# A change to a kernel

A Trainium2 kernel in Tile. Each change is traced through the code before it is run; then its result is given, and at the end why.

## The inputs

From the reference program:

~~~python
D_MODEL = 2048
BATCH = 1
SEQ = 512
DEPTH = 2
DEC_BATCH = 8
DEC_SEQ = 8
PAST_LEN = 4096
PAGE_SIZE = 128
D_MIX = D_MODEL
POOL_WIDTH = D_MIX // 2
POOL_WINDOWS = (2, 4, 8, 16)
POOL_GROUPS = len(POOL_WINDOWS)
POOL_GROUP_DIM = POOL_WIDTH // POOL_GROUPS
POOL_BUF = max(POOL_WINDOWS) - 1
RET_WIDTH = D_MIX - POOL_WIDTH
RET_HEADS = 4
RET_DK = RET_WIDTH // RET_HEADS
RET_DV = RET_WIDTH // RET_HEADS
RET_CHUNK = 128
ROPE_BASE = 10000.0
PLE_DIM = 256
EPS = 1e-6
SPLITS = (POOL_WIDTH, 2 * POOL_WIDTH, 2 * POOL_WIDTH + RET_HEADS * RET_DK,
          2 * POOL_WIDTH + 2 * RET_HEADS * RET_DK, 2 * POOL_WIDTH + 2 * RET_HEADS * RET_DK + RET_WIDTH)
IN_COLS = 2 * POOL_WIDTH + 2 * RET_HEADS * RET_DK + 2 * RET_WIDTH
kernel_name = "hybrid_pool_retention_decoder_step"
_drawn_inputs = setup_inputs
def setup_inputs(seed: int = 0) -> dict:
    key = jax.random.key(seed)
    ks = jax.random.split(key, 20)
    f32 = jnp.float32
    nrm = lambda k, shape, s: jax.random.normal(k, shape, f32) * s
    return {
        "x_prompt": nrm(ks[0], (BATCH, SEQ, D_MODEL), 1.0),
        "x_sample": nrm(ks[1], (DEC_BATCH, DEC_SEQ, D_MODEL), 1.0),
        "state_ret": nrm(ks[2], (DEPTH, DEC_BATCH, RET_HEADS, RET_DK, RET_DV), 0.5),
        "state_pool": nrm(ks[3], (DEPTH, DEC_BATCH, POOL_BUF, POOL_WIDTH), 1.0),
        "p_prompt": nrm(ks[4], (DEPTH, BATCH, SEQ, PLE_DIM), 1.0),
        "p_sample": nrm(ks[5], (DEPTH, DEC_BATCH, DEC_SEQ, PLE_DIM), 1.0),
        "w_in": nrm(ks[6], (DEPTH, D_MODEL, IN_COLS), D_MODEL ** -0.5),
        "w_pool": nrm(ks[7], (DEPTH, POOL_GROUPS, POOL_GROUP_DIM, POOL_GROUP_DIM), POOL_GROUP_DIM ** -0.5),
        "pool_scale": 1.0 + nrm(ks[8], (DEPTH, POOL_WIDTH), 0.02),
        "w_out": nrm(ks[9], (DEPTH, D_MIX, D_MODEL), D_MIX ** -0.5),
        "pre_g": 1.0 + nrm(ks[10], (DEPTH, D_MODEL), 0.02),
        "post_g": 1.0 + nrm(ks[11], (DEPTH, D_MODEL), 0.02),
        "w_ple": nrm(ks[12], (DEPTH, PLE_DIM, D_MODEL), PLE_DIM ** -0.5),
        "ple_g": 1.0 + nrm(ks[13], (DEPTH, D_MODEL), 0.02),
        "w_ple_gate": nrm(ks[14], (DEPTH, D_MODEL, D_MODEL), D_MODEL ** -0.5),
        "b_ple_gate": nrm(ks[15], (DEPTH, D_MODEL), 0.02),
    }
def setup_inputs(seed=0):
    import zlib
    import numpy as np
    out = dict(_drawn_inputs(seed))
    spreads = {}
    factors = {'pool_scale': 12.669, 'post_g': 7.836, 'ple_g': 15.225, 'b_ple_gate': 8.0}
    for name, (base, spread) in spreads.items():
        noise = np.random.default_rng([zlib.crc32(name.encode()), seed]).standard_normal(out[name].shape)
        drawn = base * np.exp(spread * noise) if base else spread * noise
        out[name] = __import__('jax').numpy.asarray(drawn.astype(out[name].dtype))
    for name, factor in factors.items():
        out[name] = (out[name] * factor).astype(out[name].dtype)
    return out
~~~

## The kernel

This version passes the check below. Parts that the changes do not touch are left out, as marked.

~~~python
from contextlib import ExitStack
import concourse.bass as bass
import concourse.tile as tile
from concourse import mybir
from concourse._compat import with_exitstack
F32 = mybir.dt.float32
F32R = mybir.dt.float32r
I32 = mybir.dt.int32
AF = mybir.ActivationFunctionType
ALU = mybir.AluOpType
PSUM = bass.MemoryType.PSUM
P = 128
L = 2
KT = 16
NP = 512
NB = 8
NS = 8
NT = NP + NB * NS
HN = NT // 2
NH = 4
DK = 256
WINDOWS = (2, 4, 8, 16)
BUF = 15
SEG = BUF + NS
EW = BUF + NP + NB * SEG
EPS = 1e-6
HB = 32
def half(ap, h):
    return ap[:, h * HN:(h + 1) * HN]
@with_exitstack
def decoder_kernel(ctx: ExitStack, tc: tile.TileContext, a, decay8):
    nc = tc.nc
    sb = ctx.enter_context(tc.tile_pool(name="sb", bufs=1))
    ps = ctx.enter_context(tc.tile_pool(name="ps", bufs=2, space=PSUM))
    BUFS = {"raw": 2, "wh": 4, "wl": 4, "S": 4, "long": 5, "tmp": 6, "d": 5, "part": 4, "x": 4, "u": 6, "g": 2, "smp": 2, "es": 2}
    def buf(tag, shape=(P, NT), dt=F32):
        return sb.tile(list(shape), dt, tag=tag, name=tag, bufs=BUFS.get(tag, 1))
    def slot(i, shape=(P, NT), dt=F32):
        return sb.tile(list(shape), dt, tag=f"m{i}", name=f"m{i}", bufs=1)
    class Ring:
        def __init__(self, first, n):
            self.first, self.n, self.i = first, n, 0
        def tile(self, shape=(P, NT), dt=F32):
            t = slot(self.first + self.i, shape, dt)
            self.i = (self.i + 1) % self.n
            return t
    def tmp():
        return buf("tmp")
    def load_const(name, shape):
        t = sb.tile(shape, F32, name="c_" + name)
        nc.sync.dma_start(out=t, in_=a[name])
        return t
    ones = sb.tile([P, P], F32, name="ones")
    nc.vector.memset(ones, 1.0)
    def dram(name, n=KT):
        return [tc.dram_tile([P, NT], F32, name=f"{name}{i}") for i in range(n)]
    x_dram, m_dram = dram("x"), [dram(f"m{l}") for l in range(L)]
    ple_dram = [dram(f"ple{l}") for l in range(L)]
    gate_dram = [dram(f"gate{l}") for l in range(L)]
    proj_dram = [dram(f"proj{l}", 48) for l in range(L)]
    def split(hi, lo, src, scale=None):
        if scale is None:
            nc.scalar.copy(hi, src)
            nc.vector.tensor_tensor(out=lo, in0=src, in1=hi.bitcast(F32), op=ALU.subtract)
        else:
            nc.scalar.activation(hi, src, AF.Copy, scale=scale)
            nc.vector.scalar_tensor_tensor(
                out=lo, in0=src, scalar=scale, in1=hi.bitcast(F32), op0=ALU.mult, op1=ALU.subtract
            )
    def load_weights(src):
        raw = buf("raw", (P, 16, P))
        nc.sync.dma_start(out=raw, in_=src)
        return raw
    def split_part(src):
        hi = buf("wh", (P, 4, P), F32R)
        lo = buf("wl", (P, 4, P), F32R)
        split(hi, lo, src)
        return hi, lo
    def split_weights(raw, first, n):
        parts = [split_part(raw[:, c:c + 4]) for c in range(first, first + n, 4)]
        return [(parts[k // 4][0][:, k % 4], parts[k // 4][1][:, k % 4]) for k in range(n)]
    def mm3(out, wh, wl, xh, xl, start, stop, **kw):
        nc.tensor.matmul(out, wh, xh, start=start, stop=False, **kw)
        nc.tensor.matmul(out, wh, xl, start=False, stop=False, **kw)
        nc.tensor.matmul(out, wl, xh, start=False, stop=stop, **kw)
    def acc_tile():
        return ps.tile([P, 512], F32, tag="acc", name="acc", bufs=4)
    def mix_tile():
        return ps.tile([P, 512], F32, tag="po", name="po", bufs=2)
    def bank(shape):
        return ps.tile(list(shape), F32, tag="pb", name="pb", bufs=2)
    def gemm(w, xs, new=acc_tile):
        acc = [new()[:, :HN] for _ in range(2)]
        n = len(w)
        for i, ((wh, wl), (xh, xl)) in enumerate(zip(w, xs)):
            for passno, (u, v) in enumerate(((wh, xh), (wh, xl), (wl, xh))):
                for h in range(2):
                    nc.tensor.matmul(
                        acc[h], u, v[:, h * HN:(h + 1) * HN],
                        start=(i == 0 and passno == 0), stop=(i == n - 1 and passno == 2),
                    )
        return acc
    def operand_set():
        return {n: [] for n in ("b11", "t1", "t2", "t3", "t4", "b21", "b22")}
    def operands(xs, pairs=range(4), ops=None):
        ops = operand_set() if ops is None else ops
        for j in pairs:
            x1, x2 = xs(2 * j), xs(2 * j + 1)
            b11, b12 = x1[:, :HN], x1[:, HN:]
            b21, b22 = x2[:, :HN], x2[:, HN:]
            o = slot(j, (P, 2, HN), F32R)
            split(o[:, 0], o[:, 1], b11)
            ops["b11"].append((o[:, 0], o[:, 1]))
            t12 = tmp()
            nc.vector.tensor_tensor(out=t12[:, :HN], in0=b12, in1=b11, op=ALU.subtract)
            nc.vector.tensor_tensor(out=t12[:, HN:], in0=b22, in1=t12[:, :HN], op=ALU.subtract)
            t34 = tmp()
            nc.vector.tensor_tensor(out=t34[:, :HN], in0=b22, in1=b12, op=ALU.subtract)
            nc.vector.tensor_tensor(out=t34[:, HN:], in0=b21, in1=t12[:, HN:], op=ALU.subtract)
            for base, src, n1, n2 in ((4, t12, "t1", "t2"), (12, t34, "t3", "t4"), (20, x2, "b21", "b22")):
                hi, lo = slot(base + 2 * j, (P, NT), F32R), slot(base + 2 * j + 1, (P, NT), F32R)
                split(hi, lo, src)
                ops[n1].append((hi[:, :HN], lo[:, :HN]))
                ops[n2].append((hi[:, HN:], lo[:, HN:]))
        return ops
    def unit(raw, ops, d0, d1, first):
        a11, a12, a21, a22 = (raw[:, 4 * i:4 * i + 4] for i in range(4))
        def combine(x, y, op, eng):
            s = buf("S", (P, 4, P))
            eng.tensor_tensor(out=s, in0=x, in1=y, op=op)
            return s
        def product(out, w, xs, start):
            wh, wl = split_part(w)
            for j, (xh, xl) in enumerate(xs):
                mm3(out, wh[:, j], wl[:, j], xh, xl, start and j == 0, j == 3, skip_group_check=True)
        def put(dst, src):
            if first:
                nc.scalar.copy(dst, src)
            else:
                nc.vector.tensor_tensor(out=dst, in0=dst, in1=src, op=ALU.add)
        def add(dst, src):
            nc.vector.tensor_tensor(out=dst, in0=dst, in1=src, op=ALU.add)
        p, q = acc_tile()[:, :HN], acc_tile()[:, :HN]
        c11, c12, c21, c22 = d0[:, :HN], d0[:, HN:], d1[:, :HN], d1[:, HN:]
        s1 = combine(a21, a22, ALU.add, nc.gpsimd)
        product(p, a11, ops["b11"], True)
        put(c11, p)
        yield
        product(q, s1, ops["t1"], True)
        s2 = combine(s1, a11, ALU.subtract, nc.vector)
        s4 = combine(a12, s2, ALU.subtract, nc.vector)
        product(p, s2, ops["t2"], False)
        put(c12, p)
        s3 = combine(a11, a21, ALU.subtract, nc.gpsimd)
        r = bank((P, HN))
        product(r, a12, ops["b21"], True)
        add(c11, r)
        product(p, s3, ops["t3"], False)
        put(c22, p)
        add(c22, q)
        yield
        product(p, a22, ops["t4"], False)
        put(c21, p)
        product(q, s4, ops["b22"], False)
        add(c12, q)
    def run_units(units):
        prev = None
        for u in units:
            next(u)
            if prev:
                next(prev, None)
            next(u)
            prev = u
        next(prev, None)
    def bcast_sum(src):
        t = [mix_tile()[:, :HN] for _ in range(2)]
        for h in range(2):
            nc.tensor.matmul(t[h], ones, half(src, h), start=True, stop=True)
        return t
    def rsqrt(out, sums, n):
        v, t = tmp(), tmp()
        for h in range(2):
            nc.vector.tensor_scalar(half(v, h), sums[h], 1.0 / n, EPS, op0=ALU.mult, op1=ALU.add)
        nc.vector.tensor_scalar(out.bitcast(I32), v.bitcast(I32), 1, None, op0=ALU.logical_shift_right)
        nc.vector.tensor_scalar(out.bitcast(I32), out.bitcast(I32), -1.0, float(0x5F3759DF), op0=ALU.mult, op1=ALU.add)
        for _ in range(3):
            nc.vector.scalar_tensor_tensor(out=t, in0=out, scalar=-0.5, in1=out, op0=ALU.mult, op1=ALU.mult)
            nc.vector.tensor_tensor(out=t, in0=t, in1=v, op=ALU.mult)
            nc.vector.scalar_tensor_tensor(out=out, in0=t, scalar=1.5, in1=out, op0=ALU.add, op1=ALU.mult)
    def square(out, src):
        if isinstance(src, list):
            for h in range(2):
                nc.scalar.activation(half(out, h), src[h], AF.Square)
        else:
            nc.scalar.activation(out, src, AF.Square)
    def square_into(acc, src, first):
        if first:
            square(acc, src)
        else:
            sq = tmp()
            square(sq, src)
            nc.gpsimd.tensor_tensor(out=acc, in0=acc, in1=sq, op=ALU.add)
    vec = {n: load_const(n, [P, L, KT]) for n in ("pre_g", "post_g", "ple_g", "b_gate")}
    vec["pool_scale"] = load_const("pool_scale", [P, L, 8])
    consts = {}
    def load_tables():
        consts["ident"] = load_const("ident", [P, P])
        consts["kdec"] = load_const("kdec", [P, NH, 4])
        consts["qdec_s"] = load_const("qdec_s", [P, NH, NS])
        consts["kdec_s"] = load_const("kdec_s", [P, NH, NS])
        consts["mask_s"] = load_const("mask_s", [64, NH, 64])
        consts["invcnt"] = load_const("invcnt", [P, 4, 16])
    def retention_state(l, h, s0_ring, qrep, kst, vst, po_s):
        for b in range(NB):
            bg, r = divmod(b, 4)
            rows = slice(32 * r, 32 * r + 32)
            s0 = s0_ring.tile((P, 2, DK))
# ... lines 218 to 221 left out
            for dt in range(2):
                nc.tensor.matmul(sp[:, dt], kst[rows, bg, dt * P:(dt + 1) * P], vst[rows, bg], start=True, stop=True)
            nc.vector.scalar_tensor_tensor(out=s0, in0=s0, scalar=decay8[h], in1=sp, op0=ALU.mult, op1=ALU.add)
            nc.sync.dma_start(out=a["new_ret_s"][l, b, h].rearrange("(t p) e -> p t e", p=P), in_=s0)
    pairs = []
    for h in range(NH):
        pairs += [8 + h, 12 + h, 16 + h, 20 + h]
    groups = (3, 2, 1, 0)
    for g in groups:
        pairs += [g, 4 + g]
    def in_first(l, raws):
        ss = buf("long") if l == 0 else stats["ss"]
        def xs(k):
            t = buf("x")
            nc.sync.dma_start(out=t, in_=a["x"][:, k] if l == 0 else x_dram[k])
            if l == 0:
                square_into(ss, t, k == 0)
            nc.scalar.activation(t, t, AF.Copy, scale=vec["pre_g"][:, l, k:k + 1])
            return t
        def rest():
            r2 = []
            for k in range(8, KT):
                t = buf("x")
                nc.sync.dma_start(out=t, in_=a["x"][:, k] if l == 0 else x_dram[k])
                if l == 0:
                    square_into(ss, t, False)
                i = 28 + 2 * (k - 8)
                hi, lo = slot(i, (P, NT), F32R), slot(i + 1, (P, NT), F32R)
                split(hi, lo, t, scale=vec["pre_g"][:, l, k:k + 1])
                r2.append((hi, lo))
            rB = buf("long")
            rsqrt(rB, bcast_sum(ss), KT * P)
            cos, sin = buf("long"), buf("long")
            nc.sync.dma_start(out=cos, in_=a["cos"])
            nc.sync.dma_start(out=sin, in_=a["sin"])
            nc.vector.tensor_tensor(out=cos, in0=cos, in1=rB, op=ALU.mult)
            nc.vector.tensor_tensor(out=sin, in0=sin, in1=rB, op=ALU.mult)
            return r2, rB, cos, sin
        ops = operands(xs)
        out = []
        keys = [("in1", p) for p in pairs] + [("in2", p) for p in pairs[:2]]
        def step(i, pr):
            fetch(l, raws, keys[i:i + 2])
            d = buf("d"), buf("d")
            yield from unit(raws.pop(("in1", pr)), ops, d[0], d[1], True)
            fetch(l, raws, keys[i + 2:i + 3])
            for c in range(2):
                nc.sync.dma_start(out=proj_dram[l][2 * pr + c], in_=d[c])
            if i == 3 and l == 0:
                load_tables()
            if i == 15:
                out.append(rest())
        run_units(step(i, pr) for i, pr in enumerate(pairs))
        return out[0]
    def fetch(l, raws, keys):
        for key in keys:
            if key not in raws:
                src = {"in1": "w_in1", "in2": "w_in2", "out": "w_out", "gate": "w_gate"}[key[0]]
                ap = a[src][l]
                for i in key[1:]:
                    ap = ap[i]
                raws[key] = load_weights(ap)
    def in_phase(l, raws, r2, rB, cos, sin):
        b_ring, st_ring, rot_ring, s0_ring = Ring(0, 12), Ring(12, 4), Ring(16, 8), Ring(24, 4)
        def columns(pr):
            keys = [("in2", p) for p in pairs] + [("out", 0, 0), ("out", 0, 1)]
            i = keys.index(("in2", pr))
            raw = raws.pop(("in2", pr))
            for c in range(2):
                t = buf("part")
                nc.sync.dma_start(out=t, in_=proj_dram[l][2 * pr + c])
                w = split_weights(raw, 8 * c, 8)
                if c == 1:
                    fetch(l, raws, keys[i + 1:i + 3])
                acc = gemm(w, r2)
                for h in range(2):
                    nc.vector.tensor_tensor(out=half(t, h), in0=acc[h], in1=half(t, h), op=ALU.add)
                yield t
        def rotary(pr):
            x = [rot_ring.tile() for _ in range(2)]
            u = [buf("d") for _ in range(2)]
            for i, t in enumerate(columns(pr)):
                nc.vector.tensor_tensor(out=x[i], in0=t, in1=cos, op=ALU.mult)
                nc.vector.tensor_tensor(out=u[i], in0=t, in1=sin, op=ALU.mult)
            nc.gpsimd.tensor_tensor(out=x[0], in0=x[0], in1=u[1], op=ALU.subtract)
            nc.gpsimd.tensor_tensor(out=x[1], in0=x[1], in1=u[0], op=ALU.add)
            return x
        def silu_gates(pr):
            for t in columns(pr):
                g, sg = buf("g"), buf("d")
                nc.vector.tensor_tensor(out=g, in0=t, in1=rB, op=ALU.mult)
                nc.scalar.activation(sg, g, AF.Sigmoid)
                nc.gpsimd.tensor_tensor(out=g, in0=g, in1=sg, op=ALU.mult)
                yield g
        def split_prompt(x):
            out = []
            for t in x:
                hi, lo = b_ring.tile((P, NP), F32R), b_ring.tile((P, NP), F32R)
                split(hi, lo, t[:, :NP])
                out.append((hi, lo))
            return out
        def by_batch(t):
            return t.rearrange("p d (b t) -> p (d b) t", t=NS)
        def sample_part(x, name, h):
            t = buf("smp", (P, 2, 64))
            for d in range(2):
                nc.vector.tensor_tensor(
                    out=t[:, d].rearrange("p (b t) -> p b t", t=NS), in0=x[d][:, NP:].rearrange("p (b t) -> p b t", t=NS),
                    in1=consts[name][:, h].unsqueeze(1).broadcast_to([P, NB, NS]), op=ALU.mult,
                )
            return t
# ... lines 333 to 349 left out
        def token_major(x, scale=None):
            out = []
            for j2 in range(2):
                tp = bank((P, 2, DK))
                for j in range(2):
                    for dt in range(2):
                        c = (2 * j2 + j) * P
                        nc.tensor.transpose(tp[:, j, dt * P:(dt + 1) * P], x[dt][:, c:c + P], consts["ident"])
                hi, lo = b_ring.tile((P, 2, DK), F32R), b_ring.tile((P, 2, DK), F32R)
                if scale is None:
                    split(hi, lo, tp)
                else:
                    for j in range(2):
                        jj = 2 * j2 + j
                        split(hi[:, j], lo[:, j], tp[:, j], scale=scale[:, jj:jj + 1])
                out += [(hi[:, j], lo[:, j]) for j in range(2)]
            return out
        def head(h):
# ... lines 368 to 381 left out
            v = [rot_ring.tile() for _ in range(2)]
# ... lines 383 to 395 left out
            for j in range(4):
# ... lines 397 to 405 left out
                sth, stl = st_ring.tile((P, NP), F32R), st_ring.tile((P, NP), F32R)
# ... lines 407 to 410 left out
            o = [rot_ring.tile() for _ in range(2)]
# ... lines 412 to 428 left out
            for e in range(2):
                for bg in range(2):
                    nc.tensor.transpose(pot[:, e, bg], osb[:, bg, e * P:(e + 1) * P], ident)
            for e in range(2):
                os = o[e][:, NP:].rearrange("p (b t) -> p b t", t=NS)
                new = pot[:, e].rearrange("p g (b r t) -> p (g b) r t", r=4, t=NS)[:, :, 0]
                nc.vector.tensor_tensor(out=os, in0=os, in1=new, op=ALU.add)
            sq, sq2 = tmp(), tmp()
            nc.scalar.activation(sq, o[0], AF.Square)
            nc.scalar.activation(sq2, o[1], AF.Square)
            nc.gpsimd.tensor_tensor(out=sq, in0=sq, in1=sq2, op=ALU.add)
            ro = tmp()
            rsqrt(ro, bcast_sum(sq), DK)
            for e in range(2):
                nc.vector.tensor_tensor(out=o[e], in0=o[e], in1=ro, op=ALU.mult)
            kt = token_major(k, scale=consts["kdec"][:, h])
            sf = bank((P, 2, DK))
            for dt in range(2):
                for j in range(4):
                    mm3(sf[:, dt], kt[j][0][:, dt * P:(dt + 1) * P], kt[j][1][:, dt * P:(dt + 1) * P],
                        vt[j][0], vt[j][1], j == 0, j == 3)
            so = s0_ring.tile((P, 2, DK))
# ... lines 451 to 455 left out
        def pool_group(g):
            w = WINDOWS[g]
            npool = buf("np", (P, 2, 9, BUF))
            wraw = buf("u", (P, 2, DK))
            nc.sync.dma_start(out=wraw, in_=a["w_pool"][l, g])
            es = buf("u", (P, 2, NB, SEG))
            nc.sync.dma_start(out=es, in_=a["state_pool"][l, :, 2 * g:2 * g + 2])
            wh, wl = buf("u", (P, 2, DK), F32R), buf("u", (P, 2, DK), F32R)
            split(wh, wl, wraw)
            xs = []
            for i, t in enumerate(columns(g)):
                e = buf("d", (P, BUF + NP))
                nc.vector.memset(e[:, :BUF], 0.0)
                nc.vector.tensor_tensor(out=e[:, BUF:], in0=t[:, :NP], in1=rB[:, :NP], op=ALU.mult)
                nc.vector.tensor_tensor(
                    out=es[:, i, :, BUF:], in0=t[:, NP:].rearrange("p (b s) -> p b s", s=NS),
                    in1=rB[:, NP:].rearrange("p (b s) -> p b s", s=NS), op=ALU.mult,
                )
                nc.scalar.copy(npool[:, i, 0], e[:, NP:NP + BUF])
                nc.scalar.copy(npool[:, i, 1:], es[:, i, :, NS:])
                s, ss, sh = e, es[:, i], 1
                while sh < w:
                    n = tmp()[:, :BUF + NP]
                    m = buf("es", (P, NB, SEG))
                    lo = 2 * sh - 1
                    nc.gpsimd.tensor_tensor(out=n[:, lo:], in0=s[:, lo:], in1=s[:, sh - 1:BUF + NP - sh], op=ALU.add)
                    nc.gpsimd.tensor_tensor(out=m[:, :, lo:], in0=ss[:, :, lo:], in1=ss[:, :, sh - 1:SEG - sh], op=ALU.add)
                    s, ss, sh = n, m, 2 * sh
                p = tmp()
                nc.vector.tensor_tensor(out=p[:, :16], in0=s[:, BUF:BUF + 16], in1=consts["invcnt"][:, g], op=ALU.mult)
                nc.vector.tensor_tensor(out=p[:, :16], in0=p[:, :16], in1=e[:, BUF:BUF + 16], op=ALU.subtract)
                nc.vector.scalar_tensor_tensor(
                    out=p[:, 16:NP], in0=s[:, BUF + 16:], scalar=1.0 / w, in1=e[:, BUF + 16:], op0=ALU.mult, op1=ALU.subtract
                )
                nc.vector.scalar_tensor_tensor(
                    out=p[:, NP:].rearrange("p (b s) -> p b s", s=NS), in0=ss[:, :, BUF:], scalar=1.0 / w,
                    in1=es[:, i, :, BUF:], op0=ALU.mult, op1=ALU.subtract,
                )
                hi, lo = buf("u", (P, NT), F32R), buf("u", (P, NT), F32R)
                split(hi, lo, p)
                xs.append((hi, lo))
            nc.sync.dma_start(out=a["new_pool"][l, :, 2 * g:2 * g + 2], in_=npool)
            for c, gate in enumerate(silu_gates(4 + g)):
                acc = gemm([(wh[:, i, c * P:(c + 1) * P], wl[:, i, c * P:(c + 1) * P]) for i in range(2)], xs, mix_tile)
                kt = 2 * g + c
                y = buf("d")
                for i in range(2):
                    nc.vector.scalar_tensor_tensor(
                        out=half(y, i), in0=acc[i], scalar=vec["pool_scale"][:, l, kt:kt + 1], in1=half(gate, i),
                        op0=ALU.mult, op1=ALU.mult,
                    )
                nc.sync.dma_start(out=m_dram[l][kt], in_=y)
        for h in range(NH):
            head(h)
        out_ops = operand_set()
        for j, g in enumerate(groups):
            pool_group(g)
            operands(mix_loader(l, 8), [j], out_ops)
        return out_ops
    def mix_loader(l, first):
        def xs(k):
            t = buf("x")
            nc.sync.dma_start(out=t, in_=m_dram[l][first + k])
            return t
        return xs
    def out_phase(l, raws, ops_out):
        mo = [None] * KT
        ssm = buf("long")
        keys = [("out", g, p) for g in range(2) for p in range(8)]
        ops = {0: ops_out}
        def out_step(n, g, p):
            cts = (2 * p, 2 * p + 1)
            if g not in ops:
                ops[g] = operands(mix_loader(l, 0))
            fetch(l, raws, keys[n:n + 2])
            if g == 0:
                for ct in cts:
                    mo[ct] = slot(28 + ct)
            yield from unit(raws.pop(keys[n]), ops[g], mo[cts[0]], mo[cts[1]], g == 0)
            fetch(l, raws, keys[n + 2:n + 3])
            if g:
                for ct in cts:
                    square_into(ssm, mo[ct], ct == 0)
        run_units(out_step(n, *key[1:]) for n, key in enumerate(keys))
        rM = buf("long")
        rsqrt(rM, bcast_sum(ssm), KT * P)
        pp = []
        for k in range(2):
            t = buf("x")
            nc.sync.dma_start(out=t, in_=a["p"][l, :, k])
            hi, lo = buf("d", (P, NT), F32R), buf("d", (P, NT), F32R)
            split(hi, lo, t)
            pp.append((hi, lo))
        ssp = buf("long")
        for c8 in range(2):
            raw = load_weights(a["w_ple"][l, :, c8 * 8:(c8 + 1) * 8].rearrange("p c k n -> p (c k) n"))
            w = split_weights(raw, 0, 16)
            for c in range(8):
                ct = c8 * 8 + c
                acc = gemm(w[2 * c:2 * c + 2], pp)
                t = tmp()
                for i in range(2):
                    nc.scalar.activation(half(t, i), acc[i], AF.Copy, scale=vec["ple_g"][:, l, ct:ct + 1])
                square_into(ssp, acc, ct == 0)
                nc.sync.dma_start(out=ple_dram[l][ct], in_=t)
        def residual(first):
            def xs(k):
                kt = first + k
                m = mo[kt]
                xr = buf("x")
                nc.sync.dma_start(out=xr, in_=a["x"][:, kt] if l == 0 else x_dram[kt])
                nc.vector.scalar_tensor_tensor(
                    out=m, in0=m, scalar=vec["post_g"][:, l, kt:kt + 1], in1=rM, op0=ALU.mult, op1=ALU.mult
                )
                nc.gpsimd.tensor_tensor(out=m, in0=m, in1=xr, op=ALU.add)
                return m
            return xs
        if l < L - 1:
            stats["ss"] = buf("long")
        rP = buf("long")
        keys = [("gate", g, p) for g in range(2) for p in range(8)]
        after = [("in1", p) for p in pairs[:2]] if l < L - 1 else []
        gate_ops = {}
        def gate_step(n, g, p):
            cts = (2 * p, 2 * p + 1)
            if g not in gate_ops:
                gate_ops[g] = operands(residual(8 * g))
            fetch(l, raws, keys[n:n + 2])
            d = [buf("part" if g else "d") for ct in cts]
            if g:
                for ct, t in zip(cts, d):
                    nc.sync.dma_start(out=t, in_=gate_dram[l][ct])
            yield from unit(raws.pop(keys[n]), gate_ops[g], d[0], d[1], g == 0)
            if n + 2 < len(keys):
                fetch(l, raws, keys[n + 2:n + 3])
            else:
                fetch(l + 1, raws, after[n + 2 - len(keys):n + 3 - len(keys)])
            for ct, t in zip(cts, d):
                if g:
                    gated(ct, t)
                else:
                    nc.sync.dma_start(out=gate_dram[l][ct], in_=t)
            if n == 1:
                rsqrt(rP, bcast_sum(ssp), KT * P)
        def gated(ct, t):
            nc.scalar.activation(t, t, AF.Sigmoid, bias=vec["b_gate"][:, l, ct:ct + 1])
            pl = buf("x")
            nc.sync.dma_start(out=pl, in_=ple_dram[l][ct])
            nc.vector.tensor_tensor(out=pl, in0=pl, in1=rP, op=ALU.mult)
            nc.vector.tensor_tensor(out=pl, in0=pl, in1=t, op=ALU.mult)
            nc.gpsimd.tensor_tensor(out=mo[ct], in0=mo[ct], in1=pl, op=ALU.add)
            if l == L - 1:
                nc.sync.dma_start(out=a["y"][:, ct], in_=mo[ct])
            else:
                nc.sync.dma_start(out=x_dram[ct], in_=mo[ct])
                square_into(stats["ss"], mo[ct], ct == 0)
        run_units(gate_step(n, *key[1:]) for n, key in enumerate(keys))
    stats = {}
    raws = {("in1", p): load_weights(a["w_in1"][0, p]) for p in pairs[:1]}
    for l in range(L):
        state = in_first(l, raws)
        ops = in_phase(l, raws, *state)
        out_phase(l, raws, ops)
def _tables(np):
    f = np.float32
    half = DK // 2
    inv = (10000.0 ** (-(np.arange(half, dtype=f) / f(half))).astype(np.float64)).astype(f)
    pos = np.concatenate([np.arange(NP), 4096 + np.tile(np.arange(NS), NB)]).astype(f)
    ang = (inv[:, None] * pos[None, :]).astype(np.float64)
    lg = np.log(f(1.0) - f(2.0) ** (f(-5.0) - np.arange(NH, dtype=f))).astype(np.float64)
    sc = DK ** -0.5
    p = np.arange(P)
    d = (np.arange(640) - P)[None, :] - p[:, None]
    mask = np.where(d[:, None] >= 0, np.exp(np.maximum(d, 0)[:, None] * lg[None, :, None]) * sc, 0.0)
    tok = np.arange(64)
    t, b = tok % NS, tok // NS
    ds = t[None, :] - t[:, None]
    ok = (b[None, :] == b[:, None]) & (ds >= 0)
    mask_s = np.where(ok[:, None], np.exp(np.maximum(ds, 0)[:, None] * lg[None, :, None]) * sc, 0.0)
    kdec = np.exp((NP - 1 - (p[:, None, None] + P * np.arange(4)[None, None, :])) * lg[None, :, None]) * sc
    ones = np.ones((P, 1, 1))
    qdec_s = ones * np.exp((t[:NS] + 1)[None, :] * lg[:, None])[None]
    kdec_s = ones * (np.exp((NS - 1 - t[:NS])[None, :] * lg[:, None]) * sc)[None]
    w = np.array(WINDOWS)
    invcnt = ones * (1.0 / np.minimum(np.arange(16)[None, :] + 1, w[:, None]))[None]
    tables = {
        "cos": np.cos(ang), "sin": np.sin(ang), "ident": np.eye(P),
        "kdec": kdec, "qdec_s": qdec_s, "kdec_s": kdec_s,
        "mask_s": mask_s, "mask_p": mask, "invcnt": invcnt,
    }
    return {k: np.ascontiguousarray(v.astype(f)) for k, v in tables.items()}, [float(np.exp(NS * g)) for g in lg]
def kernel(x_prompt, x_sample, state_ret, state_pool, p_prompt, p_sample, w_in, w_pool, pool_scale, w_out,
# ... lines 648 to 651 left out
    def cols(w):
        l, k, c = w.shape
        return np.asarray(w).reshape(l, k // P, P, c // P, P).transpose(0, 3, 2, 1, 4)
    def strassen(w):
        l, k, c = w.shape
        w = np.asarray(w).reshape(l, k // (8 * P), 4, 2, P, c // (2 * P), 2, P)
        return w.transpose(0, 1, 5, 4, 6, 3, 2, 7).reshape(l, k // (8 * P), c // (2 * P), P, 16, P)
    def per_channel(v):
        return np.asarray(v).reshape(L, -1, P).transpose(2, 0, 1)
    arrays, decay8 = _tables(np)
    x = np.concatenate([np.asarray(x_prompt).reshape(NP, -1), np.asarray(x_sample).reshape(NB * NS, -1)])
    p = np.concatenate([np.asarray(p_prompt).reshape(L, NP, -1), np.asarray(p_sample).reshape(L, NB * NS, -1)], axis=1)
    sp = np.asarray(state_pool).reshape(L, NB, BUF, 8, P).transpose(0, 4, 3, 1, 2)
    sp = np.concatenate([sp, np.zeros(sp.shape[:-1] + (NS,), sp.dtype)], axis=-1)
    arrays.update(
        x=x.T.reshape(KT, P, NT).transpose(1, 0, 2),
        p=p.transpose(0, 2, 1).reshape(L, 2, P, NT).transpose(0, 2, 1, 3),
        state_ret=np.asarray(state_ret),
        state_pool=sp.reshape(L, P, 8, NB * SEG),
        w_in1=strassen(w_in)[:, 0],
        w_in2=np.asarray(w_in).reshape(L, 2, 8, P, 24, 2, P)[:, 1].transpose(0, 3, 2, 4, 1, 5).reshape(L, 24, P, 16, P),
        w_out=strassen(w_out)[:, ::-1], w_gate=strassen(w_ple_gate),
        w_ple=cols(w_ple).transpose(0, 2, 1, 3, 4),
        w_pool=np.asarray(w_pool).reshape(L, 4, 2, P, DK).transpose(0, 1, 3, 2, 4),
        pre_g=per_channel(pre_g), post_g=per_channel(post_g), ple_g=per_channel(ple_g),
        b_gate=per_channel(b_ple_gate), pool_scale=per_channel(pool_scale),
    )
# ... lines 679 to 683 left out
    aps = {k: nc.dram_tensor("in_" + k, v.shape, mybir.dt.from_np(v.dtype), kind="ExternalInput").ap() for k, v in arrays.items()}
    aps.update({k: nc.dram_tensor("out_" + k, s, F32, kind="ExternalOutput").ap() for k, s in outs.items()})
# ... lines 686 to 699 left out
~~~

## The check

Each version is built for the chip and then run in the instruction-level simulator with its race detector on. The run must end, and the outputs must be finite and agree with the reference within bounds. A version can fail by a data race, a semaphore race, a deadlock, NaN or inf, wrong values, a read of memory that it has not written, or a refusal by the build. The simulator fills memory that was never written with NaN and refuses most reads of bytes that still belong to an earlier tile. Tile gives a tile its slot at its first write; tiles of one tag take their slots in the order in which the code first writes them, while other ready work may be reordered; a deadlock over slots is found when the kernel is built. The race detector takes semaphore waits and drains, with what follows from them, as order. Queue order serves between TensorE's matmuls and transposes, except in the row-tile case below; on another engine it does not order a compute instruction's write after an earlier compute instruction's read, whatever the distance. It also counts as data races, when nothing orders them, two engines on one PSUM bank and 32-partition quadrant, reads included; two matmuls from different row tiles of one tiling mode into one bank and quadrant; and two Pool instructions in which different Q7 cores both read or both write the same 16 partitions, the cores being counted from each operand's start partition. A wait on an engine's compute instruction covers its earlier compute instructions. Most reads of SBUF or PSUM bytes last written under another tensor's name are refused, padding included.

## Change 1, to the kernel above

~~~diff
--- before.py
+++ after.py
@@ -1,4 +1,4 @@
-from contextlib import ExitStack
+from contextlib import ExitStack, nullcontext
 import concourse.bass as bass
 import concourse.tile as tile
 from concourse import mybir
@@ -17,6 +17,7 @@
 NS = 8
 NT = NP + NB * NS
 HN = NT // 2
+QN = NT // 4
 NH = 4
 DK = 256
 WINDOWS = (2, 4, 8, 16)
@@ -32,7 +33,7 @@
     nc = tc.nc
     sb = ctx.enter_context(tc.tile_pool(name="sb", bufs=1))
     ps = ctx.enter_context(tc.tile_pool(name="ps", bufs=2, space=PSUM))
-    BUFS = {"raw": 2, "wh": 4, "wl": 4, "S": 4, "long": 5, "tmp": 6, "d": 5, "part": 4, "x": 4, "u": 6, "g": 2, "smp": 2, "es": 2}
+    BUFS = {"raw": 2, "wh": 4, "wl": 4, "S": 3, "long": 5, "tmp": 5, "d": 5, "part": 4, "x": 4, "u": 6, "g": 2, "smp": 2, "es": 2}
     def buf(tag, shape=(P, NT), dt=F32):
         return sb.tile(list(shape), dt, tag=tag, name=tag, bufs=BUFS.get(tag, 1))
     def slot(i, shape=(P, NT), dt=F32):
@@ -50,8 +51,12 @@
         t = sb.tile(shape, F32, name="c_" + name)
         nc.sync.dma_start(out=t, in_=a[name])
         return t
-    ones = sb.tile([P, P], F32, name="ones")
+    ones = sb.tile([P, 32], F32, name="ones")
     nc.vector.memset(ones, 1.0)
+    pick = sb.tile([P, P], F32, name="pick")
+    nc.vector.memset(pick, 0.0)
+    for q in range(4):
+        nc.vector.memset(pick[32 * q:32 * q + 1], 1.0)
     def dram(name, n=KT):
         return [tc.dram_tile([P, NT], F32, name=f"{name}{i}") for i in range(n)]
     x_dram, m_dram = dram("x"), [dram(f"m{l}") for l in range(L)]
@@ -61,10 +66,10 @@
     def split(hi, lo, src, scale=None):
         if scale is None:
             nc.scalar.copy(hi, src)
-            nc.vector.tensor_tensor(out=lo, in0=src, in1=hi.bitcast(F32), op=ALU.subtract)
+            return nc.vector.tensor_tensor(out=lo, in0=src, in1=hi.bitcast(F32), op=ALU.subtract)
         else:
             nc.scalar.activation(hi, src, AF.Copy, scale=scale)
-            nc.vector.scalar_tensor_tensor(
+            return nc.vector.scalar_tensor_tensor(
                 out=lo, in0=src, scalar=scale, in1=hi.bitcast(F32), op0=ALU.mult, op1=ALU.subtract
             )
     def load_weights(src):
@@ -102,24 +107,32 @@
         return acc
     def operand_set():
         return {n: [] for n in ("b11", "t1", "t2", "t3", "t4", "b21", "b22")}
-    def operands(xs, pairs=range(4), ops=None):
+    def order(ops):
+        return tc.issue_after(ops["tail"].ins) if "tail" in ops else nullcontext()
+    def own_slots(j):
+        return [(lambda dims, i=i: slot(i, dims, F32R)) for i in (j, 4 + 2 * j, 5 + 2 * j, 12 + 2 * j, 13 + 2 * j, 20 + 2 * j, 21 + 2 * j)]
+    def spare_slots():
+        return [(lambda dims, tag=tag: buf(tag, dims, F32R)) for tag in ["part"] + 6 * ["u"]]
+    def operands(xs, pairs=range(4), ops=None, tag="d", slots=own_slots):
         ops = operand_set() if ops is None else ops
         for j in pairs:
-            x1, x2 = xs(2 * j), xs(2 * j + 1)
+            new = iter(slots(j))
+            with order(ops):
+                x1, x2 = xs(2 * j), xs(2 * j + 1)
             b11, b12 = x1[:, :HN], x1[:, HN:]
             b21, b22 = x2[:, :HN], x2[:, HN:]
-            o = slot(j, (P, 2, HN), F32R)
+            o = next(new)((P, 2, HN))
             split(o[:, 0], o[:, 1], b11)
             ops["b11"].append((o[:, 0], o[:, 1]))
-            t12 = tmp()
+            t12 = buf(tag)
             nc.vector.tensor_tensor(out=t12[:, :HN], in0=b12, in1=b11, op=ALU.subtract)
             nc.vector.tensor_tensor(out=t12[:, HN:], in0=b22, in1=t12[:, :HN], op=ALU.subtract)
-            t34 = tmp()
+            t34 = buf(tag)
             nc.vector.tensor_tensor(out=t34[:, :HN], in0=b22, in1=b12, op=ALU.subtract)
-            nc.vector.tensor_tensor(out=t34[:, HN:], in0=b21, in1=t12[:, HN:], op=ALU.subtract)
-            for base, src, n1, n2 in ((4, t12, "t1", "t2"), (12, t34, "t3", "t4"), (20, x2, "b21", "b22")):
-                hi, lo = slot(base + 2 * j, (P, NT), F32R), slot(base + 2 * j + 1, (P, NT), F32R)
-                split(hi, lo, src)
+            ops["tail"] = nc.vector.tensor_tensor(out=t34[:, HN:], in0=b21, in1=t12[:, HN:], op=ALU.subtract)
+            for src, n1, n2 in ((t12, "t1", "t2"), (t34, "t3", "t4"), (x2, "b21", "b22")):
+                hi, lo = next(new)((P, NT)), next(new)((P, NT))
+                ops["last"] = split(hi, lo, src)
                 ops[n1].append((hi[:, :HN], lo[:, :HN]))
                 ops[n2].append((hi[:, HN:], lo[:, HN:]))
         return ops
@@ -139,7 +152,7 @@
             else:
                 nc.vector.tensor_tensor(out=dst, in0=dst, in1=src, op=ALU.add)
         def add(dst, src):
-            nc.vector.tensor_tensor(out=dst, in0=dst, in1=src, op=ALU.add)
+            return nc.vector.tensor_tensor(out=dst, in0=dst, in1=src, op=ALU.add)
         p, q = acc_tile()[:, :HN], acc_tile()[:, :HN]
         c11, c12, c21, c22 = d0[:, :HN], d0[:, HN:], d1[:, :HN], d1[:, HN:]
         s1 = combine(a21, a22, ALU.add, nc.gpsimd)
@@ -162,7 +175,7 @@
         product(p, a22, ops["t4"], False)
         put(c21, p)
         product(q, s4, ops["b22"], False)
-        add(c12, q)
+        ops["tail"] = add(c12, q)
     def run_units(units):
         prev = None
         for u in units:
@@ -172,21 +185,27 @@
             next(u)
             prev = u
         next(prev, None)
-    def bcast_sum(src):
-        t = [mix_tile()[:, :HN] for _ in range(2)]
-        for h in range(2):
-            nc.tensor.matmul(t[h], ones, half(src, h), start=True, stop=True)
-        return t
-    def rsqrt(out, sums, n):
-        v, t = tmp(), tmp()
-        for h in range(2):
-            nc.vector.tensor_scalar(half(v, h), sums[h], 1.0 / n, EPS, op0=ALU.mult, op1=ALU.add)
-        nc.vector.tensor_scalar(out.bitcast(I32), v.bitcast(I32), 1, None, op0=ALU.logical_shift_right)
-        nc.vector.tensor_scalar(out.bitcast(I32), out.bitcast(I32), -1.0, float(0x5F3759DF), op0=ALU.mult, op1=ALU.add)
+    def token_sums(sums, src, start, stop):
+        for q in range(4):
+            nc.tensor.matmul(sums[32 * q:32 * q + 32], ones, src[:, q * QN:(q + 1) * QN], start=start, stop=stop)
+    def rsqrt(out, srcs, n, sums=None):
+        if sums is None:
+            sums = mix_tile()[:, :QN]
+            for i, src in enumerate(srcs):
+                token_sums(sums, src, i == 0, i == len(srcs) - 1)
+        v, t, r = (w[:, i * QN:(i + 1) * QN] for w in (tmp(),) for i in range(3))
+        nc.vector.tensor_scalar(v, sums, 1.0 / n, EPS, op0=ALU.mult, op1=ALU.add)
+        nc.vector.tensor_scalar(r.bitcast(I32), v.bitcast(I32), 1, None, op0=ALU.logical_shift_right)
+        nc.vector.tensor_scalar(r.bitcast(I32), r.bitcast(I32), -1.0, float(0x5F3759DF), op0=ALU.mult, op1=ALU.add)
         for _ in range(3):
-            nc.vector.scalar_tensor_tensor(out=t, in0=out, scalar=-0.5, in1=out, op0=ALU.mult, op1=ALU.mult)
+            nc.vector.scalar_tensor_tensor(out=t, in0=r, scalar=-0.5, in1=r, op0=ALU.mult, op1=ALU.mult)
             nc.vector.tensor_tensor(out=t, in0=t, in1=v, op=ALU.mult)
-            nc.vector.scalar_tensor_tensor(out=out, in0=t, scalar=1.5, in1=out, op0=ALU.add, op1=ALU.mult)
+            nc.vector.scalar_tensor_tensor(out=r, in0=t, scalar=1.5, in1=r, op0=ALU.add, op1=ALU.mult)
+        for q in range(4):
+            part = slice(32 * q, 32 * q + 32)
+            rows = (bank((P, QN)) if q % 2 else mix_tile()[:, :QN])
+            nc.tensor.matmul(rows, pick[part], r[part], start=True, stop=True)
+            nc.scalar.copy(out[:, q * QN:(q + 1) * QN], rows)
     def square(out, src):
         if isinstance(src, list):
             for h in range(2):
@@ -229,13 +248,12 @@
     groups = (3, 2, 1, 0)
     for g in groups:
         pairs += [g, 4 + g]
-    def in_first(l, raws):
+    def in_first(l, raws, ops):
         ss = buf("long") if l == 0 else stats["ss"]
         def xs(k):
             t = buf("x")
-            nc.sync.dma_start(out=t, in_=a["x"][:, k] if l == 0 else x_dram[k])
-            if l == 0:
-                square_into(ss, t, k == 0)
+            nc.sync.dma_start(out=t, in_=a["x"][:, k])
+            square_into(ss, t, k == 0)
             nc.scalar.activation(t, t, AF.Copy, scale=vec["pre_g"][:, l, k:k + 1])
             return t
         def rest():
@@ -250,14 +268,15 @@
                 split(hi, lo, t, scale=vec["pre_g"][:, l, k:k + 1])
                 r2.append((hi, lo))
             rB = buf("long")
-            rsqrt(rB, bcast_sum(ss), KT * P)
+            rsqrt(rB, [ss], KT * P)
             cos, sin = buf("long"), buf("long")
             nc.sync.dma_start(out=cos, in_=a["cos"])
             nc.sync.dma_start(out=sin, in_=a["sin"])
             nc.vector.tensor_tensor(out=cos, in0=cos, in1=rB, op=ALU.mult)
             nc.vector.tensor_tensor(out=sin, in0=sin, in1=rB, op=ALU.mult)
             return r2, rB, cos, sin
-        ops = operands(xs)
+        if ops is None:
+            ops = operands(xs)
         out = []
         keys = [("in1", p) for p in pairs] + [("in2", p) for p in pairs[:2]]
         def step(i, pr):
@@ -276,7 +295,7 @@
     def fetch(l, raws, keys):
         for key in keys:
             if key not in raws:
-                src = {"in1": "w_in1", "in2": "w_in2", "out": "w_out", "gate": "w_gate"}[key[0]]
+                src = {"in1": "w_in1", "in2": "w_in2", "out": "w_out", "gate1": "w_gate1", "gate2": "w_gate2"}[key[0]]
                 ap = a[src][l]
                 for i in key[1:]:
                     ap = ap[i]
@@ -308,10 +327,9 @@
             return x
         def silu_gates(pr):
             for t in columns(pr):
-                g, sg = buf("g"), buf("d")
+                g = buf("g")
                 nc.vector.tensor_tensor(out=g, in0=t, in1=rB, op=ALU.mult)
-                nc.scalar.activation(sg, g, AF.Sigmoid)
-                nc.gpsimd.tensor_tensor(out=g, in0=g, in1=sg, op=ALU.mult)
+                nc.scalar.activation(g, g, AF.Silu)
                 yield g
         def split_prompt(x):
             out = []
@@ -436,9 +454,8 @@
             sq, sq2 = tmp(), tmp()
             nc.scalar.activation(sq, o[0], AF.Square)
             nc.scalar.activation(sq2, o[1], AF.Square)
-            nc.gpsimd.tensor_tensor(out=sq, in0=sq, in1=sq2, op=ALU.add)
             ro = tmp()
-            rsqrt(ro, bcast_sum(sq), DK)
+            rsqrt(ro, [sq, sq2], DK)
             for e in range(2):
                 nc.vector.tensor_tensor(out=o[e], in0=o[e], in1=ro, op=ALU.mult)
             kt = token_major(k, scale=consts["kdec"][:, h])
@@ -510,7 +527,7 @@
         out_ops = operand_set()
         for j, g in enumerate(groups):
             pool_group(g)
-            operands(mix_loader(l, 8), [j], out_ops)
+            operands(mix_loader(l, 8), [j], out_ops, tag="part")
         return out_ops
     def mix_loader(l, first):
         def xs(k):
@@ -522,23 +539,29 @@
         mo = [None] * KT
         ssm = buf("long")
         keys = [("out", g, p) for g in range(2) for p in range(8)]
-        ops = {0: ops_out}
+        ops = {0: ops_out, 1: operand_set()}
         def out_step(n, g, p):
             cts = (2 * p, 2 * p + 1)
-            if g not in ops:
-                ops[g] = operands(mix_loader(l, 0))
             fetch(l, raws, keys[n:n + 2])
             if g == 0:
                 for ct in cts:
                     mo[ct] = slot(28 + ct)
             yield from unit(raws.pop(keys[n]), ops[g], mo[cts[0]], mo[cts[1]], g == 0)
             fetch(l, raws, keys[n + 2:n + 3])
+            if g == 0 and 3 <= p < 7:
+                j = p - 4
+                with order(ops[0]):
+                    operands(mix_loader(l, 0), [j + 1], ops[1], slots=(lambda _: spare_slots()) if j < 0 else lambda _: own_slots(j))
             if g:
                 for ct in cts:
-                    square_into(ssm, mo[ct], ct == 0)
+                    if ct < KT - 2:
+                        square_into(ssm, mo[ct], ct == 0)
         run_units(out_step(n, *key[1:]) for n, key in enumerate(keys))
         rM = buf("long")
-        rsqrt(rM, bcast_sum(ssm), KT * P)
+        last = [tmp() for _ in range(2)]
+        for i, t in enumerate(last):
+            square(t, mo[KT - 2 + i])
+        rsqrt(rM, [ssm] + last, KT * P)
         pp = []
         for k in range(2):
             t = buf("x")
@@ -546,17 +569,18 @@
             hi, lo = buf("d", (P, NT), F32R), buf("d", (P, NT), F32R)
             split(hi, lo, t)
             pp.append((hi, lo))
-        ssp = buf("long")
+        sums = mix_tile()[:, :QN]
         for c8 in range(2):
             raw = load_weights(a["w_ple"][l, :, c8 * 8:(c8 + 1) * 8].rearrange("p c k n -> p (c k) n"))
             w = split_weights(raw, 0, 16)
             for c in range(8):
                 ct = c8 * 8 + c
                 acc = gemm(w[2 * c:2 * c + 2], pp)
-                t = tmp()
+                t, sq = buf("part"), tmp()
+                square(sq, acc)
                 for i in range(2):
-                    nc.scalar.activation(half(t, i), acc[i], AF.Copy, scale=vec["ple_g"][:, l, ct:ct + 1])
-                square_into(ssp, acc, ct == 0)
+                    nc.scalar.copy(half(t, i), acc[i])
+                token_sums(sums, sq, ct == 0, ct == KT - 1)
                 nc.sync.dma_start(out=ple_dram[l][ct], in_=t)
         def residual(first):
             def xs(k):
@@ -567,41 +591,19 @@
                 nc.vector.scalar_tensor_tensor(
                     out=m, in0=m, scalar=vec["post_g"][:, l, kt:kt + 1], in1=rM, op0=ALU.mult, op1=ALU.mult
                 )
-                nc.gpsimd.tensor_tensor(out=m, in0=m, in1=xr, op=ALU.add)
+                nc.vector.tensor_tensor(out=m, in0=m, in1=xr, op=ALU.add)
                 return m
             return xs
         if l < L - 1:
             stats["ss"] = buf("long")
         rP = buf("long")
-        keys = [("gate", g, p) for g in range(2) for p in range(8)]
-        after = [("in1", p) for p in pairs[:2]] if l < L - 1 else []
-        gate_ops = {}
-        def gate_step(n, g, p):
-            cts = (2 * p, 2 * p + 1)
-            if g not in gate_ops:
-                gate_ops[g] = operands(residual(8 * g))
-            fetch(l, raws, keys[n:n + 2])
-            d = [buf("part" if g else "d") for ct in cts]
-            if g:
-                for ct, t in zip(cts, d):
-                    nc.sync.dma_start(out=t, in_=gate_dram[l][ct])
-            yield from unit(raws.pop(keys[n]), gate_ops[g], d[0], d[1], g == 0)
-            if n + 2 < len(keys):
-                fetch(l, raws, keys[n + 2:n + 3])
-            else:
-                fetch(l + 1, raws, after[n + 2 - len(keys):n + 3 - len(keys)])
-            for ct, t in zip(cts, d):
-                if g:
-                    gated(ct, t)
-                else:
-                    nc.sync.dma_start(out=gate_dram[l][ct], in_=t)
-            if n == 1:
-                rsqrt(rP, bcast_sum(ssp), KT * P)
         def gated(ct, t):
             nc.scalar.activation(t, t, AF.Sigmoid, bias=vec["b_gate"][:, l, ct:ct + 1])
             pl = buf("x")
             nc.sync.dma_start(out=pl, in_=ple_dram[l][ct])
-            nc.vector.tensor_tensor(out=pl, in0=pl, in1=rP, op=ALU.mult)
+            nc.vector.scalar_tensor_tensor(
+                out=pl, in0=pl, scalar=vec["ple_g"][:, l, ct:ct + 1], in1=rP, op0=ALU.mult, op1=ALU.mult
+            )
             nc.vector.tensor_tensor(out=pl, in0=pl, in1=t, op=ALU.mult)
             nc.gpsimd.tensor_tensor(out=mo[ct], in0=mo[ct], in1=pl, op=ALU.add)
             if l == L - 1:
@@ -609,13 +611,59 @@
             else:
                 nc.sync.dma_start(out=x_dram[ct], in_=mo[ct])
                 square_into(stats["ss"], mo[ct], ct == 0)
-        run_units(gate_step(n, *key[1:]) for n, key in enumerate(keys))
+        keys = [("gate1", p) for p in range(8)] + [("gate2", p) for p in range(8)]
+        if l < L - 1:
+            keys += [("in1", p) for p in pairs[:2]]
+        def fetch_gate(n, m):
+            for i in range(n, min(m, len(keys))):
+                fetch(l if i < 16 else l + 1, raws, keys[i:i + 1])
+        gate_ops = operands(residual(0), tag="u")
+        def gate_step(p):
+            fetch_gate(p, p + 2)
+            d = [buf("d") for _ in range(2)]
+            yield from unit(raws.pop(("gate1", p)), gate_ops, d[0], d[1], True)
+            fetch_gate(p + 2, p + 3)
+            for c in range(2):
+                nc.sync.dma_start(out=gate_dram[l][2 * p + c], in_=d[c])
+            if p == 0:
+                rsqrt(rP, None, KT * P, sums)
+            if p < 4:
+                hi, lo = (buf("u" if p < 3 else "g", (P, NT), F32R) for _ in range(2))
+            else:
+                hi, lo = (slot(m, (P, NT), F32R) for m in ((3, 10), (11, 18), (19, 26), (27, 2))[p - 4])
+            with order(gate_ops):
+                split(hi, lo, x2(p))
+            g2.append((hi, lo))
+        x2, g2 = residual(8), []
+        run_units(gate_step(p) for p in range(8))
+        def next_xs(k):
+            t = buf("x")
+            nc.scalar.activation(t, mo[k], AF.Copy, scale=vec["pre_g"][:, l + 1, k:k + 1])
+            return t
+        next_ops = operand_set() if l < L - 1 else None
+        for p in range(8):
+            raw = raws.pop(("gate2", p))
+            for c in range(2):
+                ct = 2 * p + c
+                t = buf("part")
+                nc.sync.dma_start(out=t, in_=gate_dram[l][ct])
+                w = split_weights(raw, 8 * c, 8)
+                if c == 1:
+                    fetch_gate(p + 9, p + 11)
+                acc = gemm(w, g2)
+                for h in range(2):
+                    nc.vector.tensor_tensor(out=half(t, h), in0=acc[h], in1=half(t, h), op=ALU.add)
+                gated(ct, t)
+            if l < L - 1 and p >= 4:
+                operands(next_xs, [p - 4], next_ops)
+        return next_ops
     stats = {}
     raws = {("in1", p): load_weights(a["w_in1"][0, p]) for p in pairs[:1]}
+    ops = None
     for l in range(L):
-        state = in_first(l, raws)
+        state = in_first(l, raws, ops)
         ops = in_phase(l, raws, *state)
-        out_phase(l, raws, ops)
+        ops = out_phase(l, raws, ops)
 def _tables(np):
     f = np.float32
     half = DK // 2
@@ -656,6 +704,10 @@
         l, k, c = w.shape
         w = np.asarray(w).reshape(l, k // (8 * P), 4, 2, P, c // (2 * P), 2, P)
         return w.transpose(0, 1, 5, 4, 6, 3, 2, 7).reshape(l, k // (8 * P), c // (2 * P), P, 16, P)
+    def second_half(w):
+        l, k, c = w.shape
+        w = np.asarray(w).reshape(l, 2, 8, P, c // (2 * P), 2, P)[:, 1]
+        return w.transpose(0, 3, 2, 4, 1, 5).reshape(l, c // (2 * P), P, 16, P)
     def per_channel(v):
         return np.asarray(v).reshape(L, -1, P).transpose(2, 0, 1)
     arrays, decay8 = _tables(np)
@@ -669,8 +721,8 @@
         state_ret=np.asarray(state_ret),
         state_pool=sp.reshape(L, P, 8, NB * SEG),
         w_in1=strassen(w_in)[:, 0],
-        w_in2=np.asarray(w_in).reshape(L, 2, 8, P, 24, 2, P)[:, 1].transpose(0, 3, 2, 4, 1, 5).reshape(L, 24, P, 16, P),
-        w_out=strassen(w_out)[:, ::-1], w_gate=strassen(w_ple_gate),
+        w_in2=second_half(w_in),
+        w_out=strassen(w_out)[:, ::-1], w_gate1=strassen(w_ple_gate)[:, 0], w_gate2=second_half(w_ple_gate),
         w_ple=cols(w_ple).transpose(0, 2, 1, 3, 4),
         w_pool=np.asarray(w_pool).reshape(L, 4, 2, P, DK).transpose(0, 1, 3, 2, 4),
         pre_g=per_channel(pre_g), post_g=per_channel(post_g), ple_g=per_channel(ple_g),
~~~

### Trace

1. Hunks, in order.
 - Import `nullcontext`; `QN = 144`; `S` 4→3, `tmp` 6→5.
 - `ones` becomes [P,32]; new `pick` [P,P].
 - `split` returns its vector instruction.
 - `operands` gains `tag`, `slots`, `order`, `spare_slots`; `t12`/`t34` leave `tmp`.
 - `unit` records `ops["tail"]`.
 - `bcast_sum` gives way to `token_sums`; `rsqrt` works on 144 columns and spreads its result with `pick` through `po` and `pb`.
 - `in_first` accepts ready operands; `silu_gates` uses `AF.Silu`.
 - `head` passes `[sq, sq2]`; pool operands use tag `part`.
 - `out_phase` builds group 1 operands early, keeps PLE sums in a `po` tile, and runs the gate as a Strassen first half plus a plain second half.
 - The host adds `second_half`, `w_gate1`, `w_gate2`.

2. Space. `S` loses 128·4·4 = 2048 bytes per partition, `tmp` loses 2304, `ones` loses 384, and `pick` adds 512. Use falls.

3. `token_sums`. `sums[32*q:32*q+32]` is [32,144], `ones` is [128,32] and `src[:, q*QN:(q+1)*QN]` is [128,144]. The four slices cover 0..575. Output starts are 0, 32, 64, 96, which are legal column tiles. Do four open groups in one bank clear each other? The Trainium skill's PSUM page gives the zero region as the bank times the written quadrants and calls groups in different quadrants independent. Each quadrant gets its own `start`, so later calls accumulate properly.

4. `rsqrt` arithmetic. Every row of a quadrant holds the same sum. `v`, `t`, `r` are columns 0..143, 144..287, 288..431 of one 576-column `tmp`, all written before being read. One PSUM input is taken by the first vector instruction. `pick` is 0 everywhere and 1 on rows 0, 32, 64, 96, so `pick[part].T @ r[part]` gives row 32q of `r` on all 128 partitions. All of `r` is finite, so zero weights add no NaN. The output covers all four column slices.

5. Row tiles. The four spreading matmuls start at partitions 0, 32, 64, 96, thus in different row tiles. Do two meet in one bank? q=0 and q=2 take `mix_tile`, q=1 and q=3 take `bank`. With `sums` in `po` slot A, q=0 goes to B and q=2 to A after the vector read of `sums`; q=1 and q=3 take the two `pb` slots. Live tiles never share a bank. A later reuse waits for `nc.scalar.copy(out[...], rows)`, which itself waited for its matmul, so no bank is shared without order.

6. The long-lived `sums`. It is written for ct 0..15 and read at gate step p=0. Between them the PLE gemms use `acc` and the gate units use `acc` and `pb`; no other `po` tile is asked for. Then q=0 gets the free slot and q=2 the one `sums` releases. No cycle.

7. `S` at 3. Code order is s1, s2, s4, s3 per unit, then the next s1'. s3 takes s1's slot, which is free after its split and the s2 combine. s1' takes s2's, free after s2's split and the s4 combine. s2' follows the previous unit's last part, where s4 is split; s3 was consumed before. No holder whose slot is taken here needs the waiting tile or a later one.

8. Group 1 operands in `out_step`. At p=3, pair 0 goes to one `part` and six `u` tiles; pool groups have finished with these. At p=4, pair 1 writes m0, m4, m5, m12, m13, m20, m21, which `ops_out` pair 0 still holds for units 5..7. Does this overwrite live data? A tile's release depends on all its accessors, including ones traced later, so the writes wait through unit 7.

9. Can that wait close a cycle? While blocked, pairs 1..3 hold `x` (one x2 each; the third pair brings the count to 4) and `d`: 2+2+2 = 6 against 5. The sixth `t34` waits until pair 1's `t12` is split, which needs unit 7's t1 and t2 products. Units 5..7 use `raw`, `S`, `wh`, `wl`, `acc`, `pb` and mo slots, none of `x` or `d`. Unit 8's b11 needs only x1 of each pair. The `issue_after` edges all point backward to a finished unit's `add(c12, q)`. It drains forward.

10. Indices: p=3..6 appends pairs 0..3, loading `m_dram` 0..7, matching `w_out[:, ::-1]` group 1. `square_into` skips ct 14 and 15, and `last` supplies those two, so `rM` sums all 16.

11. Gate first half. `residual(0)` updates mo[0..7]; `x2(p)` updates mo[8..15] once each. g2 storage: p=0..2 take six `u`, p=3 two `g`, p=4..7 slots (3,10),(11,18),(19,26),(27,2). Those belong to `gate_ops` pairs 3 and 2 and free by the end of unit 7, which needs no g2 tile. `xr` is consumed before the split, so `x` does not jam.

12. Fetches. Step 7 fetches keys 7, 8 and then 9. The second loop pops key 8 at p=0 and fetches 9 and 10 at c=1; at p=7 it fetches 16 and 17, the next layer's `in1`. On the last layer `min(m, len(keys))` stops at 16. No missing key.

13. Gate second half. `second_half` ends as (l, column pair, P, 2, 8, P), the same form as `w_in2`, so `split_weights(raw, 8 * c, 8)` selects column c. g2[k] is mo[8+k], the second K half. The partial from `gate_dram` is added, then `gated` applies bias and sigmoid. `ple_g` moved from the stored value to the `scalar_tensor_tensor`; the sums still come from unscaled `acc`. Values agree.

14. `next_ops`. Pair j at p=4+j reads mo[2j], mo[2j+1], finished at p ≤ 3. Pair 2 wants m2, held by g2[7] until the p=7 gemm. It then holds one `x` (x1), leaving three; p=7's two `pl` tiles precede pair 3's loads and are freed by `gated`. Pair 3's slots free after the last gemm. No cycle. m28..m43 are reused for r2 only after mo's last readers.

15. Layer 1. `xs` is not called, so hard-coded `a["x"]` is right; `stats["ss"]` was accumulated for ct 0..15, and `rest` skips squaring there.

16. `AF.Silu` in place on `g` equals x·sigmoid(x); the engine lists Silu. `head` is partly left out; its printed `rsqrt` call needs `po` slots that the old pair of broadcast tiles also needed. Its `pb` use at that point is not all visible.

17. Weighing. No fault was found. The riskiest access is pair 1..3 writing slots still read by group 0, closed by the release after all accessors and by units 5..7 using no `x` or `d`. Next is the row-tile spread, closed by separate banks. A pass is forecast, with residual doubt over slot scheduling.

Verdict before the run: it passes the check (chance of passing: 76 in 100).

### Result

The version passed the check.

## Why change 1 passed

A near version failed with a data race:

~~~text
PsumBankConflict: PSUM bank conflict (core 0): PE WRITE(po_2726) and the earlier PE WRITE(po_2726) both use PSUM bank 7, partitions 0-31, and nothing orders them: the earlier instruction is PE instruction #1426 and engine PE is only synchronized with PE instructions through #1408. PSUM collision: two Tensor Engine matmuls from different row tiles (stationary operands at SBUF partitions 0 and 32, tiling mode 32x128) write the same PSUM bank quadrant (partitions 0-127 and 0-127) without ordering. The PE array runs different row tiles of one tiling mode concurrently; on trn2 this is NRT error 1004 (PSUM_COLLISION) at 4 or more fp32 columns per matmul and silently wrong sums at 1-2 columns.
[cut]
~~~

From that version to this one:

~~~diff
--- before.py
+++ after.py
@@ -202,10 +202,9 @@
             nc.vector.tensor_tensor(out=t, in0=t, in1=v, op=ALU.mult)
             nc.vector.scalar_tensor_tensor(out=r, in0=t, scalar=1.5, in1=r, op0=ALU.add, op1=ALU.mult)
-        for h in range(2):
-            rows = mix_tile()[:, :HN]
-            for q in (2 * h, 2 * h + 1):
-                part = slice(32 * q, 32 * q + 32)
-                nc.tensor.matmul(rows[:, (q % 2) * QN:(q % 2 + 1) * QN], pick[part], r[part], start=True, stop=True)
-            nc.scalar.copy(half(out, h), rows)
+        for q in range(4):
+            part = slice(32 * q, 32 * q + 32)
+            rows = (bank((P, QN)) if q % 2 else mix_tile()[:, :QN])
+            nc.tensor.matmul(rows, pick[part], r[part], start=True, stop=True)
+            nc.scalar.copy(out[:, q * QN:(q + 1) * QN], rows)
     def square(out, src):
         if isinstance(src, list):
~~~

The easiest place to break is the end of `rsqrt`. `pick[part]` and `r[part]` start at partitions 0, 32, 64 and 96, so the four spreading matmuls sit in four row tiles, and each output covers all 128 partitions. The deciding rule, stated by the message and by the Trainium skill's PSUM page, is that matmuls of different row tiles of one tiling mode may not write one bank and quadrant unordered; queue order does not serve there.

The line that keeps it right is `rows = (bank((P, QN)) if q % 2 else mix_tile()[:, :QN])`: each q has its own tile, alternating between `pb` and `po`. When a slot returns, its new writer waits for `nc.scalar.copy(out[:, q * QN:(q + 1) * QN], rows)`, which itself waited for the earlier matmul.

The near version took one `rows = mix_tile()[:, :HN]` for `q in (2 * h, 2 * h + 1)`. Its message fits: PE writes `po_2726` twice in bank 7, from stationary partitions 0 and 32, so q=0 and q=1; the earlier write is #1426, and PE is synchronized only through #1408. Different columns of the bank did not help. At 144 columns per matmul this is the error 1004 case on the chip.

`token_sums` shares one bank safely: `ones` spans all 128 rows, so its four matmuls differ only in column tile.

The trace in hindsight. The forecast was right. Step 5 decided it: it asked whether two of the row tiles at 0, 32, 64 and 96 meet in one bank, and closed that with the separate `po` and `pb` tiles and the copy before reuse, the very point on which the near version failed. Step 3 rightly found the sums to be column tiles in separate quadrants, though it asked only about cleared bits and not about row tiles. One count is off: step 9's `x` count holds only from unit 7's b11 products on. Before them the split into `o` waits too, for m0 and m1, so pairs 1 and 2 hold x1 as well as x2, all four `x` slots, and pair 3 cannot load yet. Units 5..7 use no `x`, so the conclusion stands. Step 16 rested on left-out lines of `head` for its `pb` use. The pass settles the slot-scheduling doubt of steps 8, 9 and 14 for the build, and the numerics of steps 4, 13 and 16 for the simulator; how the chip evaluates Silu was not run.

To carry over. When a change adds matmuls of one tiling mode whose operands start at different 32-partition offsets, check that any two of them from different row tiles writing the same PSUM bank and quadrant have a wait or an explicit drain between them, even at disjoint columns; separate tiles per row tile keep them in separate banks or, when a slot returns, give that wait.
